# A change to a kernel

A Trainium2 kernel in raw Bass. Each change is traced through the code before it is run; then its result is given, and at the end why.

## The inputs

From the reference program:

~~~python
D_MODEL = 1024
BATCH = 1
SEQ = 1024
DEPTH = 1
DEC_BATCH = 8
DEC_SEQ = 1
PAST_LEN = 8192
PAGE_SIZE = 128
D_MIX = D_MODEL
ATTN_WIDTH = D_MIX // 2
S5_WIDTH = D_MIX - ATTN_WIDTH
HEAD_DIM = 64
V_DIM = 2 * HEAD_DIM
N_HEADS = ATTN_WIDTH // V_DIM
ROT_DIM = HEAD_DIM // 4
ROPE_THETA = 500000.0
Q_BLOCK = 128
S5_GROUP = 16
S5_GROUPS = S5_WIDTH // S5_GROUP
S5_STATE = 64
N_GROUPS_MOE = 4
EXP_PER_GROUP = 8
N_EXPERTS = N_GROUPS_MOE * EXP_PER_GROUP
TOP_K_IN_GROUP = 2
D_EXPERT = D_MODEL // 4
PROJ_COLS = 2 * N_HEADS * HEAD_DIM * 2 + N_HEADS * V_DIM + S5_WIDTH
EPS = 1e-5
NEG_INF = -1e30
kernel_name = "hymba_diffattn_s5_hmoe_step"
~~~

The reference program's inputs, by name, type and shape:

~~~text
x_prompt: float32 [1, 1024, 1024]
x_sample: float32 [8, 1, 1024]
cache_k: float32 [1, 640, 128, 8, 64]
cache_v: float32 [1, 640, 128, 4, 128]
state_s5_re: float32 [1, 8, 32, 64]
state_s5_im: float32 [1, 8, 32, 64]
page_table: int32 [8, 64]
ln1_g: float32 [1, 1024]
w_in: float32 [1, 1024, 2048]
lambda_q1: float32 [1, 64]
lambda_k1: float32 [1, 64]
lambda_q2: float32 [1, 64]
lambda_k2: float32 [1, 64]
subln_g: float32 [1, 128]
s5_a_re: float32 [1, 32, 64]
s5_a_im: float32 [1, 32, 64]
s5_log_dt: float32 [1, 32]
s5_b_re: float32 [1, 32, 64, 16]
s5_b_im: float32 [1, 32, 64, 16]
s5_c_re: float32 [1, 32, 16, 64]
s5_c_im: float32 [1, 32, 16, 64]
s5_d: float32 [1, 512]
w_glu: float32 [1, 512, 512]
b_glu: float32 [1, 512]
w_out: float32 [1, 1024, 1024]
ln2_g: float32 [1, 1024]
w_router_group: float32 [1, 1024, 4]
b_router_group: float32 [1, 4]
w_router_expert: float32 [1, 4, 1024, 8]
b_router_expert: float32 [1, 4, 8]
w_gate: float32 [1, 32, 1024, 256]
w_up: float32 [1, 32, 1024, 256]
w_down: float32 [1, 32, 256, 1024]
ln_f_g: float32 [1024]
~~~

## The kernel

This version passes the check below. Parts that the changes do not touch are left out, as marked.

~~~python
import numpy as np
import concourse.bass as bass
from concourse import mybir
from contextlib import ExitStack
SEQ, NB, D = 1024, 8, 1024
TT = SEQ + NB
KD = D // 128
NT = SEQ // 128
H, HD, VD = 4, 64, 128
QKW = 2 * H * HD
PROJ = 4 * QKW
NPAGE, PG = 64, 128
POOL = NB * NPAGE * 5 // 4
RING = 16
GRP = 8
TURNS = NPAGE // RING
SPP = 4
NPASS = NB // SPP
UPB = NPAGE // GRP
# ... lines 20 to 46 left out
QP = 4
PARTS = GRP // QP
def psum_keys(unit):
    k, a = unit[0], unit[1:]
    first = len(a) > 1 and a[-1] == 0
    return {
        "stats": [(("ss",), 2)], "dqkv": [(("dp",), 1)], "dprep": [(("rep",), 2), (("dqt",), 1)],
        "u": [(("u",) + a[:2], 1)] if first else [],
        "k": [(("k",) + a[:1], 1)] if first else [], "kt": [(("kT",) + a, 1)],
        "v": [(("v",) + a[:1], 1)] if first else [],
        "q": [(("q",) + a[:1], 1)] if first else [], "qt": [(("qT",) + a, 1)],
# ... lines 58 to 63 left out
        "out": [(("o",) + a[:2], 1)] if first or a == (NT,) else [],
# ... lines 65 to 68 left out
def streams():
    dec = []
    for x in range(NPASS):
        for t in range(TURNS):
            for g in range(2):
                for y in range(SPP):
                    dec += [(("K", x, t, g, y, p), 0.98, [(("ov", SPP * x - 1), 0.8)] if x else []) for p in range(PARTS)]
        dec += [(("m1", x), 0.8, [(dec[-1][0], 0.9)]), (("m2", x), 0.3, [(("m1", x), 3.3)]),
                (("m3", x), 0.3, [(("m2", x), 1.0)]), (("pt", x), 2.3, [(("m3", x), 3.2)])]
        for y in range(SPP):
            b = SPP * x + y
            for t in range(TURNS):
                for g in range(2):
# ... lines 82 to 85 left out
                    dec += [(("V", x, y, t, g, p), 0.98, []) for p in range(1, PARTS)]
            dec.append((("ov", b), 0.4, [(("V", x, y, TURNS - 1, 1, PARTS - 1), 1.5)]))
# ... lines 88 to 91 left out
    half = 3.56
    proj = []
    for n in range(4):
        for a in range(2):
            proj += [(("u", n, a, f), half, []) for f in range(2)]
    for i in range(NT):
        proj += [(("k", i, f), half, []) for f in range(2)]
        if i:
            proj.append((("kt", i - 1), 0.6, [(("k", i - 1, 1), 3.5)]))
    proj.append((("v", 0, 0), half, []))
    proj.append((("kt", NT - 1), 0.6, [(("k", NT - 1, 1), 3.5)]))
    proj.append((("v", 0, 1), half, []))
    for i in range(1, NT):
        proj += [(("v", i, f), half, []) for f in range(2)]
    qs = []
    for i in range(NT):
        x = [(("qt", i - 2), 1.5)] if i >= 2 else [(("v", NT - 1, 1), 0)]
        qs += [(("q", i, 0), half, x), (("q", i, 1), half, [])]
    qt = [(("qt", i), 0.6, [(("q", i, 1), 3.5)] + ([(("S", i - 1, H - 1), 0)] if i else [])) for i in range(NT)]
    S, C, T, O = [], [], [], []
    heads = [(i, h) for i in range(NT) for h in range(H)]
    for n, (i, h) in enumerate(heads):
# ... lines 114 to 136 left out
    for n in range(4):
        late += [(("glu", n, a), half, [(("ld1",), 14.0)]) for a in range(2)]
# ... lines 139 to 141 left out
    for i in range(NT):
        x = [(("ld3",), 9.0), (("glu", 4, 0), 2.5), (("ot", NT - 1), 1.0)]
        late += [(("out", i, a, f), half, x) for a in range(2) for f in range(2)]
# ... lines 145 to 152 left out
def hold(unit):
    k, w = unit[0], 0.128 * (unit[1] + 1) if len(unit) > 1 else 0
    return {"S": 3.0 + 3.0 * w, "T": 0.5 + 0.8 * w, "O": 0.5, "pt": 1.3, "bY": 5.0, "bP": 1.5, "bK": 1.6,
            "bX": 0.8, "q": 0.8, "k": 0.8, "v": 0.8, "hT": 1.5, "out": 1.0}.get(k, 1.0)
def make_plan():
# ... lines 158 to 161 left out
    land, gone, due = [0.0] * (RING // QP), [], 0.0
    kept, never = {}, 1e9
    def place(unit):
        p, spots = nxt, []
        for key, n in psum_keys(unit):
# ... lines 167 to 171 left out
    while True:
        heads = []
        for rank, k in enumerate(lists):
            if at[k] < len(lists[k]):
                unit, cost, after = lists[k][at[k]]
                if all(x in end for x, _ in after):
                    ready = max([end[x] + lag for x, lag in after] + [0.0])
                    if unit[0] in "KV":
                        ready = max(ready, land[len(gone)] + 0.3, due)
                    ready = max([ready] + [free[b] for p, n in place(unit)[1] for b in range(p, p + n)])
# ... lines 182 to 186 left out
        unit, cost, _ = lists[k][at[k]]
        at[k] += 1
        t = max(t, ready) + cost
        end[unit] = t
        nxt, spots = place(unit)
        for p, n in spots:
            for b in range(p, p + n):
                free[b] = t + hold(unit)
                later = ("bG",) + unit[1:] if unit[0] == "bY" else unit[:-1] + (1,) if unit[0] in HALVES and len(unit) > 2 else None
# ... lines 196 to 198 left out
        for b in kept.get(unit, []):
            free[b] = t + 1.0
        if unit[0] in "KV":
            gone.append(t)
            land.append(max(land[-1], t + PAGE_LAG) + PAGE_US)
            due = max(due + PACE, t - 2 * PARTS * PACE)
        assert t < never
        plan.append(unit)
    return plan
def banks(plan):
    spot, held, count, p = {}, [None] * BANKS, [0] * BANKS, 0
    for unit in plan:
        for key, n in psum_keys(unit):
# ... lines 212 to 219 left out
def hymba_step(nc, io):
# ... lines 221 to 226 left out
    for unit in PLAN:
        if unit[0] in ("stats", "dout", "hn") or (unit[0] == "O" and unit[2] == H - 1):
            POW[unit] = len(POW)
    ctx = ExitStack()
    with ctx:
        def sb(name, shape, dt=f32):
            return ctx.enter_context(nc.sbuf_tensor(name, shape, dt))
        def sem(name):
            return ctx.enter_context(nc.semaphore(name))
# ... lines 236 to 244 left out
        ring = sb("ring", [128, RING, 512])
        dv = sb("dv", [NB, QKW])
        qpad = sb("qpad", [128, H, NB, 32])
        knT = sb("knT", [128, H, NB])
        sall = sb("sall", [128, TURNS, 512])
# ... lines 250 to 252 left out
        wmap = sb("wmap", [128, SPP + 1, H])
# ... lines 254 to 326 left out
        R = [region(b, SEQ, "p (t n) -> p t n", t=NT) for b in (21504, 22528)]
# ... lines 328 to 330 left out
        xmf, ringf = xm[:, :, :].rearrange("p k n -> p (k n)"), ring[:, :, :].rearrange("p a n -> p (a n)")
        WX = [region(21504, 6144), ringf[:, 0:6144], region(9216, 6144), xmf[:, 0:6144]]
        Wgu = [w[:, 0:4096].rearrange("p (k n) -> p k n", k=KD) for w in WX]
        Wdn = [w[:, 4096:6144].rearrange("p (k n) -> p k n", k=2) for w in WX]
        hg = [qpad[:, :, :, :].rearrange("p h b n -> p (h b n)"), ringf[:, 6144:7168]]
        hgT = [x.rearrange("p (k n) -> p k n", k=KD) for x in (region(28280, 1024), xmf[:, 6144:7168])]
        yb = [region(15360 + 1024 * s, 1024) for s in range(2)]
        tg, he, heT_ = ([region(17408 + 512 * a + 256 * s, 256) for s in range(2)] for a in range(3))
        lnf = region(19456, D)
        yg = [[w[:, 2048 * s + 1024 * c:2048 * s + 1024 * c + 1024] for c in range(2)]
              for w in (WX[2], WX[0], WX[3]) for s in range(3)]
        SC = ctx.enter_context(nc.psum_tensor("SC", [128, 512], f32))
        OD = ctx.enter_context(nc.psum_tensor("OD", [128, 512], f32))
        nkP, mxT, mbP, lP, aP = OD[0:32, 0:NB], OD[0:1, 128:256], OD[:, 256:257], OD[:, 257:258], OD[:, 260:264]
        WA = ctx.enter_context(nc.psum_tensor("WA", [128, 512 * BANKS], f32))
        W = [WA[:, 1024 * i:1024 * i + 1024] for i in range(3)]
        ps_full = [sem(f"ps_full{i}") for i in range(BANKS)]
        ps_free = [sem(f"ps_free{i}") for i in range(BANKS)]
        s_cst, s_lamv, s_lam = sem("s_cst"), sem("s_lamv"), sem("s_lam")
        s_wk = [sem(f"s_wk{k}") for k in range(KD)]
        s_xk = [sem(f"s_xk{k}") for k in range(KD)]
        s_pg = [sem(f"s_pg{k}") for k in range(RING // QP)]
        s_pgfree = sem("s_pgfree")
        s_tab = sem("s_tab")
        s_sq, s_sqread, s_xg, s_rstd, s_rep = sem("s_sq"), sem("s_sqread"), sem("s_xg"), sem("s_rstd"), sem("s_rep")
        s_dq, s_drope, s_dst, s_qbd = sem("s_dq"), sem("s_drope"), sem("s_dst"), sem("s_qbd")
        s_u = sem("s_u")
        s_k, s_q, s_v, s_kr, s_qr, s_kT, s_qT = (sem(x) for x in (
            "s_k", "s_q", "s_v", "s_kr", "s_qr", "s_kT", "s_qT"))
        s_kst = [sem(f"s_kst{n}") for n in range(2)]
        s_vst = sem("s_vst")
        s_mx, s_exp, s_comb, s_ATs, s_att = sem("s_mx"), sem("s_exp"), sem("s_comb"), sem("s_ATs"), sem("s_att")
        s_ms, s_rs = sem("s_ms"), sem("s_rs")
        s_mix = sem("s_mix")
        s_score, s_evac, s_nk, s_m1, s_mT, s_mrep, s_mb, s_nb, s_pexp = (sem(x) for x in (
            "s_score", "s_evac", "s_nk", "s_m1", "s_mT", "s_mrep", "s_mb", "s_nb", "s_pexp"))
        s_l, s_lP, s_ptw, s_pv, s_o4, s_aP, s_ad, s_ad2, s_dmix = (sem(x) for x in (
            "s_l", "s_lP", "s_ptw", "s_pv", "s_o4", "s_aP", "s_ad", "s_ad2", "s_dmix"))
        s_ust = [sem(f"s_ust{n}") for n in range(2)]
        s_dve5, s_act5, s_ld5, s_uz, s_u5, s_Td, s_h0, s_dk = (sem(x) for x in (
            "s_dve5", "s_act5", "s_ld5", "s_uz", "s_u5", "s_Td", "s_h0", "s_dk"))
        s_pA, s_pB, s_pt5, s_ks, s_Xs, s_scan, s_sqy, s_gx, s_g5, s_y5, s_yst = (sem(x) for x in (
            "s_pA", "s_pB", "s_pt5", "s_ks", "s_Xs", "s_scan", "s_sqy", "s_gx", "s_g5", "s_y5", "s_yst"))
        s_zt, s_mix2, s_wl, s_wo, s_x1 = (sem(x) for x in ("s_zt", "s_mix2", "s_wl", "s_wo", "s_x1"))
        s_xo, s_sq2, s_h2, s_h2T = (sem(x) for x in (
            "s_xo", "s_sq2", "s_h2", "s_h2T"))
        s_hst = [sem(f"s_hst{n}") for n in range(2)]
        s_fx = sem("s_fx")
        s_rexp, s_rex2, s_oh, s_lst, s_route = (sem(x) for x in ("s_rexp", "s_rex2", "s_oh", "s_lst", "s_route"))
        m_w = [sem(f"m_w{n}") for n in range(4)]
        m_hg = [sem(f"m_hg{n}") for n in range(2)]
        m_st = [sem(f"m_st{n}") for n in range(2)]
        m_sd = [sem(f"m_sd{n}") for n in range(2)]
        m_T, m_hT, m_gu, m_th, m_he, m_heT, m_heS, m_y, m_ys = (sem(x) for x in (
            "m_T", "m_hT", "m_gu", "m_th", "m_he", "m_heT", "m_heS", "m_y", "m_ys"))
        s_stored = sem("s_stored")
        s_row, s_col = sem("s_row"), sem("s_col")
        f_g = s_xk + [sem("f_gd")]
        f_gf, f_x, f_sq, f_ms, f_rs, f_out, f_st = (sem(x) for x in (
            "f_gf", "f_x", "f_sq", "f_ms", "f_rs", "f_out", "f_st"))
        def slot(*key):
            p, n = SPOT[key][0:2]
            return WA[:, 512 * p:512 * p + 512 * n]
        def filled(*key):
            return ps_full[SPOT[key][0]], SPOT[key][2]
        def full_sem(*key):
            return ps_full[SPOT[key][0]]
        def free_sem(*key):
            return ps_free[SPOT[key][0]]
        def vacant(eng, *key):
            for p, count in SPOT[key][3]:
                eng.wait_ge(ps_free[p], count)
        def ytile(y):
            return tqv[:, y, :, :]
        def ypsum(n, y):
            return slot("Y", n, y).rearrange("p (e c) -> p e c", e=2)[:, :, 0:2 * (NC + NB)]
        block = ctx.enter_context(nc.Block())
        @block.sync
        def _(sp):
            sp.dma_start(ptab[:, :], io["page_table"]).then_inc(s_tab, 16)
            for k in range(KD):
                sp.dma_start(xm[:, k, :], io["xT"][k, :, :]).then_inc(s_xk[k], 16)
                for n, w in enumerate((w_q, w_k, w_v, w_u)):
# ... lines 414 to 438 stand in the diff
            sp.wait_ge(s_route, 1)
            weights(slice(0, 1), 0)
            sp.wait_ge(s_pgfree, RING // QP + NB * 2 * NPAGE // QP)
            weights(slice(1, 2), 1)
            sp.wait_ge(*filled("o", NT))
            weights(slice(2, 3), 2)
            weights(slice(3, 4), 3)
            n4 = sp.value_load(plan_t[0:1, MAXT:MAXT + 1], min_val=NE // 4, max_val=MAXT // 4)
            with sp.Fori(1, n4) as q:
                for v in range(4):
                    e = sp.value_load(plan_t[0:1, bass.ds(4 * q + v, 1)], min_val=0, max_val=NE - 1)
                    sp.wait_ge(m_y, 4 * q + (v - 3))
                    weights(bass.ds(e, 1), v)
            sp.wait_ge(s_stored, 1)
            for i in range(NT):
                for c in range(2):
                    sp.dma_start(yg[i][c], io["y_scratch"][SEQ * c + 128 * i:SEQ * c + 128 * i + 128, :]).then_inc(f_g[i], 16)
            for i in range(NT + 1):
                sp.wait_ge(f_out, i + 1)
                if i < NT:
                    sp.dma_start(io["y_p"][i, :, :], x1[:, i, :]).then_inc(f_st, 16)
                else:
                    sp.dma_start(io["y_s"], x1[0:NB, NT, :]).then_inc(f_st, 16)
            sp.wait_ge(f_st, 16 * (NT + 1))
        @block.gpsimd
        def _(gp):
            gp.dma_start(consts[:, :], io["consts"]).then_inc(s_cst, 16)
            gp.dma_start(colw[:, :], io["colw"]).then_inc(s_cst, 16)
            gp.dma_start(rope[:, :, :], io["rope"]).then_inc(s_cst, 16)
            gp.dma_start(br[:, :], io["b_r"].partition_broadcast(128)).then_inc(s_cst, 16)
            gp.dma_start(wr[:, :, :], io["w_r"]).then_inc(s_cst, 16)
            gp.dma_start(bglu[:, :], io["b_glu"]).then_inc(s_cst, 16)
            gp.dma_start(lamv[:, :, :], io["lamv"].partition_broadcast(128)).then_inc(s_lamv, 16)
            gp.dma_start(par, io["s5_par"]).then_inc(s_ld5, 16)
            gp.dma_start(bc, io["s5_bc"]).then_inc(s_ld5, 16)
            def stats():
                gp.memset(qpad[:, :, :, :], 0.0).then_inc(s_qbd, 1)
                gp.wait_ge(s_cst, 96)
                root(rstd[:, :], ("stats",))
            def root(x, key):
                gp.wait_ge(s_ms, POW[key] + 1)
                gp.tensor_tensor(x, x, consts[0:x.shape[0], C_NH:C_NH + 1].to_broadcast(list(x.shape)), ALU.pow).then_inc(s_rs, 1)
            def O(i, h):
                if h == H - 1:
                    root(st[:, 24:28], ("O", i, h))
            def dout():
                root(st[0:32, 30:31], ("dout",))
            def dqkv():
                gp.wait_ge(s_drope, 1)
                gp.dma_start(io["v_s"], dv[:, :]).then_inc(s_dst, 16)
                gp.dma_start(io["k_s"], qk[0:NB, QKW:2 * QKW]).then_inc(s_dst, 16)
            def dprep():
                gp.wait_ge(*filled("dqt"))
                gp.memset(U[:, :, 0:NB], 0.0)
                gp.memset(U[:, :, NB + NC:UC], 0.0)
                gp.drain().then_inc(s_uz, 1)
                gp.wait_ge(s_qbd, 2)
                gp.dma_start(io["us_scratch"].rearrange("n p b -> p n b"), usT).then_inc(s_dst, 16)
            def u(n, a, f):
                if a == 1 and f == 1:
                    gp.wait_ge(s_u, 2 * n + 2)
                    gp.dma_start(io["u_scratch"][n, :, :, :], ustage[n % 2]).then_inc(s_ust[n % 2], 16)
                    if n == 3:
                        gp.memset(T5, 0.0).then_inc(s_uz, 1)
            def k(i, f):
                if f == 1:
                    gp.wait_ge(s_kr, i + 1)
                    gp.dma_start(io["k_p"][i, :, :], kbuf[i % 2]).then_inc(s_kst[i % 2], 16)
            def v(i, f):
                if f == 1:
                    gp.wait_ge(s_v, i + 1)
                    gp.dma_start(io["v_p"][i, :, :], V[:, i, :]).then_inc(s_vst, 16)
            def bU(n):
                if n:
                    gp.wait_ge(*filled("Y", n - 1, 1))
                else:
                    gp.wait_ge(s_dst, 48)
                    gp.wait_ge(s_uz, 2)
                gp.wait_ge(s_ust[n % 2], 16 * (n // 2 + 1))
                src = io["u_scratch"][n, :, :, :].rearrange("(g h) s c -> h g s c", h=W5)
# ... lines 519 to 573 left out
            def gather(q, v):
                gp.indirect_dma_start(hg[v % 2][0:CAP, :], None, io["h2_scratch"],
                                      bass.IndirectOffsetOnAxis(ap=idc[0:CAP, v:v + 1], axis=0))\
                    .then_inc(m_hg[v % 2], 16)
            def scatter(q, v):
                gp.wait_ge(m_ys, 4 * q + (v + 1))
                gp.dma_start(io["y_dec"][bass.ds(4 * NB * q + NB * v, NB), :], yb[v % 2][CAP:128, :]).then_inc(m_sd[v % 2], 16)
                gp.indirect_dma_start(io["y_scratch"], bass.IndirectOffsetOnAxis(ap=idc[0:CAP, 4 + v:5 + v], axis=0),
# ... lines 582 to 590 left out
            for unit in PLAN:
                if unit[0] in todo:
                    todo[unit[0]](*unit[1:])
            gp.wait_ge(s_pgfree, RING // QP + NB * 2 * NPAGE // QP)
# ... lines 595 to 609 left out
            for c in range(2):
                gp.indirect_dma_start(yg[NT][c][0:NB, :], None, io["y_dec"][0:NE * NB, :],
                                      bass.IndirectOffsetOnAxis(ap=rows[0:NB, c:c + 1], axis=0)).then_inc(f_g[NT], 16)
# ... lines 613 to 626 left out
        def _(act):
# ... lines 628 to 633 left out
            def dqkv():
                act.wait_ge(*filled("dp"))
                for n, out in enumerate((qk[0:NB, 0:QKW], qk[0:NB, QKW:2 * QKW], dv[:, :], du)):
# ... lines 637 to 698 left out
                    act.drain().then_inc(free_sem("S", i, h, c), 1)
# ... lines 700 to 712 left out
            def K(x, t, g, y, p):
                if y < SPP - 1 or p < PARTS - 1:
                    return
                if t == 0 and g == 0 and x:
                    act.wait_ge(s_pv, SPP * x)
                act.wait_ge(s_score, 2 * (TURNS * x + t) + g + 1)
                act.activation(sall[:, t, 256 * g:256 * g + 256], (SC, OD)[g][:, 0:256],
# ... lines 720 to 799 left out
            for unit in PLAN:
                if unit[0] in todo:
                    todo[unit[0]](*unit[1:])
# ... lines 803 to 806 left out
            def turned(q, v):
                act.wait_ge(m_heT, 4 * q + (v + 1))
                act.activation(heT_[v % 2], (SC, OD)[v % 2][:, 0:256], ACT.Copy, scale=0.5).then_inc(m_heS, 1)
            def store(q, v, first=False):
                act.wait_ge(m_y, 4 * q + (v + 1))
                if not (first and v < 2):
# ... lines 813 to 815 left out
            def step(q, v, first=False, last=False):
# ... lines 817 to 819 left out
                store(q, v, first)
# ... lines 821 to 824 left out
            for v in range(4):
                step(0, v, first=True)
# ... lines 827 to 842 left out
        def _(dve):
# ... lines 844 to 878 left out
            def stats():
# ... lines 880 to 886 left out
                dve.tensor_copy(sumrow[:, SEQ:TT], SC[0:1, 0:NB])
# ... lines 888 to 890 left out
                dve.scalar_tensor_tensor(wmap[:, 0:SPP, :].rearrange("p y h -> p (y h)"), consts[:, C_M1:C_M1 + SPP * H],
                                         lamt[:, 7:8], consts[:, C_M0:C_M0 + SPP * H], MUL, ADD)
                dve.drain()
                dve.wait_ge(s_col, 1)
                mean_sq(rstd[:, 0:NT], OD[:, 0:NT], D)
                mean_sq(rstd[0:NB, NT:NT + 1], OD[0:NB, NT:NT + 1], D)
# ... lines 897 to 914 left out
            def dprep():
# ... lines 916 to 918 left out
                for h in range(H):
                    for c in range(2):
                        for y in range(SPP):
                            dve.tensor_copy(qpad[64 * c:64 * c + 64, h, y::SPP, 8 * y + 2 * h + c],
                                            src[64 * c:64 * c + 64, 0, h, y::SPP])
# ... lines 924 to 994 left out
            def m1(x):
# ... lines 996 to 1001 left out
                dve.wait_ge(s_evac, 2 * TURNS * (x + 1))
# ... lines 1003 to 1022 left out
            def ov(b):
                x, y = divmod(b, SPP)
# ... lines 1025 to 1029 left out
                dve.tensor_copy(o4s[:, :], SC[:, :])
                dve.tensor_scalar(wmap[:, SPP, :], wmap[:, y, :], mrow[:, 4:5], None, MUL)
# ... lines 1032 to 1330 left out
            def pick_b(lo, hi):
# ... lines 1332 to 1338 left out
                for c, hot in enumerate((hot1, hot2)):
# ... lines 1340 to 1474 left out
            for unit in PLAN:
                if unit[0] in todo:
                    todo[unit[0]](*unit[1:])
            def silu(q, v, more=True):
                gu = W[2][:, 512 * (v % 2):512 * (v % 2) + 512]
                if more:
                    dve.tensor_copy(idc[:, v:v + 1], ids[:, bass.ds(4 * q + (v + 4), 1)])
                dve.wait_ge(m_th, 4 * q + (v + 1))
                dve.tensor_copy(idc[:, 4 + v:5 + v], dst[:, bass.ds(4 * q + v, 1)])
# ... lines 1484 to 1537 left out
        def _(pe):
            def mm(out, lhsT, rhs, first=True, last=True, **kw):
                return pe.matmul(out, lhsT, rhs, start=first, stop=last, **kw)
            def stats():
                pe.nop().then_inc(s_pgfree, RING // QP)
                pe.wait_ge(s_cst, 96)
                for k in range(KD):
                    pe.wait_ge(s_sq, k + 1)
                    for out, c0, c1 in ((slot("ss")[:, 0:512], 0, 512), (slot("ss")[:, 512:SEQ], 512, SEQ),
                                        (SC[:, 0:NB], SEQ, TT)):
                        last = mm(out, ones, sq[:, k % 2, c0:c1], k == 0, k == KD - 1)
# ... lines 1549 to 1552 left out
                for t in range(NT + 1):
                    cols = sumrow[:, 128 * t:128 * t + 128] if t < NT else sumrow[:, SEQ:TT]
                    last = mm(OD[0:(NB if t == NT else 128), t:t + 1], cols, ones[0:1, 0:1], True, True,
                              skip_group_check=True)
                last.then_inc(s_col, 1)
            def dqkv():
                pe.wait_ge(s_xg, KD)
                vacant(pe, "dp")
                for k in range(KD):
                    pe.wait_ge(s_wk[k], 64)
                    for n, w in enumerate((w_q, w_k, w_v, w_u)):
                        last = mm(slot("dp")[32 * n:32 * n + NB, 0:512], xm[:, k, SEQ:TT], w[:, k, :], k == 0, k == KD - 1)
                last.then_inc(full_sem("dp"), 1)
            def dprep():
                pe.wait_ge(s_rep, 1)
                vacant(pe, "rep")
                for i in range(NT):
                    last = mm(slot("rep")[:, 128 * i:128 * i + 128], ones, diag[:, i, :])
# ... lines 1571 to 1573 left out
                for j in range(3 * H):
                    src = qk[0:NB, 128 * j:128 * j + 128] if j < 2 * H else du[:, 128 * (j - 2 * H):128 * (j - 2 * H) + 128]
                    last = pe.transpose(slot("dqt")[:, NB * j:NB * j + NB], src, ident[0:NB, 0:NB])
                last.then_inc(full_sem("dqt"), 1)
            def u(n, a, f):
                if f == 0:
                    vacant(pe, "u", n, a)
                for k in range(4 * f, 4 * f + 4):
                    last = mm(slot("u", n, a)[:, :], w_u[:, k, 128 * n:128 * n + 128], xm[:, k, 512 * a:512 * a + 512],
                              k == 0, k == KD - 1)
                if f == 1:
                    last.then_inc(full_sem("u", n, a), 1)
            def product(key, w, i, f):
                if f == 0:
                    vacant(pe, key, i)
                for k in range(4 * f, 4 * f + 4):
                    last = mm(slot(key, i)[:, :], xm[:, k, 128 * i:128 * i + 128], w[:, k, :], k == 0, k == KD - 1)
                if f == 1:
                    last.then_inc(full_sem(key, i), 1)
            def k_(i, f):
                product("k", w_k, i, f)
            def v(i, f):
                product("v", w_v, i, f)
            def q(i, f):
                product("q", w_q, i, f)
            def kt(i):
                pe.wait_ge(s_kr, i + 1)
                vacant(pe, "kT", i)
                for j in range(H):
                    last = pe.transpose(slot("kT", i)[:, 128 * j:128 * j + 128], kbuf[i % 2][:, 128 * j:128 * j + 128], ident)
                last.then_inc(full_sem("kT", i), 1)
            def qt(i):
                pe.wait_ge(s_qr, i + 1)
                vacant(pe, "qT", i)
                for j in range(H):
                    last = pe.transpose(slot("qT", i)[:, 128 * j:128 * j + 128], kbuf[i % 2][:, 128 * j:128 * j + 128], ident)
                last.then_inc(full_sem("qT", i), 1)
            def S(i, h):
                w = 128 * (i + 1)
                pe.wait_ge(s_qT, i + 1)
                pe.wait_ge(s_kT, i + 1)
                for c in range(2):
                    vacant(pe, "S", i, h, c)
                    for a in range(0, w, 512):
                        b = min(w, a + 512)
                        last = mm(slot("S", i, h, c)[:, a:b], qT[64 * c:64 * c + 64, h, :],
                                  kT[64 * c:64 * c + 64, h, a:b])
                    last.then_inc(full_sem("S", i, h, c), 1)
            def T(i, h):
                n = H * i + h
                pe.wait_ge(s_comb, n + 1)
                vacant(pe, "AT", i, h)
                for j in range(i + 1):
                    last = pe.transpose(slot("AT", i, h)[:, 128 * j:128 * j + 128],
                                        P[:, n % 2, 0, 128 * j:128 * j + 128], ident)
                last.then_inc(full_sem("AT", i, h), 1)
            def O(i, h):
                n = H * i + h
                vacant(pe, "O", i, h)
                pe.wait_ge(s_ATs, n + 1)
                pe.wait_ge(s_v, i + 1)
                for j in range(i + 1):
                    last = mm(slot("O", i, h)[:, 0:VD], P[:, n % 2, 1, 128 * j:128 * j + 128],
                              V[:, j, VD * h:VD * h + VD], j == 0, j == i)
                last.then_inc(full_sem("O", i, h), 1)
            def ot(i):
                pe.wait_ge(s_att, i + 1)
                vacant(pe, "oT", i)
                for h in range(H):
                    last = pe.transpose(slot("oT", i)[:, 128 * h:128 * h + 128], att[:, 128 * h:128 * h + 128], ident)
                last.then_inc(full_sem("oT", i), 1)
            def landed(x, unit, half, p):
                pe.wait_ge(s_pg[PARTS * half + p], 16 * QP * (SPP * UPB * x + unit // 2 + 1))
            def K(x, t, g, y, p):
                if t + g + y + p == 0:
                    pe.wait_ge(s_qbd, 2)
                    pe.wait_ge(s_rstd, 1)
                    if x:
                        pe.wait_ge(s_ad, SPP * x)
                landed(x, 2 * SPP * t + SPP * g + y, y % 2, p)
# ... lines 1654 to 1662 stand in the diff
                    return
                last.then_inc(s_score, 1)
                pe.wait_ge(s_score, 2 * (TURNS * x + t) + g + 1)
                pe.nop().then_inc(s_pgfree, 1)
            def m1(x):
                pe.wait_ge(s_evac, 2 * TURNS * (x + 1))
                for y in range(SPP):
                    for h in range(H):
                        last = mm(nkP, qpad[:, h, SPP * x + y, :], knT[:, h, :], h + y == 0, h == H - 1 and y == SPP - 1)
                last.then_inc(s_nk, 1)
            def m2(x):
                pe.wait_ge(s_m1, x + 1)
                pe.transpose(mxT, mrow[:, 0:1], ident).then_inc(s_mT, 1)
            def m3(x):
                pe.wait_ge(s_mrep, x + 1)
                mm(mbP, mrep[:, :, :].rearrange("a j e -> a (j e)"), ones[0:1, 0:1]).then_inc(s_mb, 1)
            def pt(x):
                pe.wait_ge(s_pexp, x + 1)
                for n in range(4):
                    vacant(pe, "PT", x, n)
                    for j in range(4):
                        last = pe.transpose(slot("PT", x, n)[:, 128 * j:128 * j + 128],
                                            sall[:, n, 128 * j:128 * j + 128], ident)
                    last.then_inc(full_sem("PT", x, n), 1)
                vacant(pe, "PTn", x)
                pe.transpose(slot("PTn", x)[0:NB, 0:128], snew[:, :], ident).then_inc(full_sem("PTn", x), 1)
                pe.wait_ge(s_l, x + 1)
                mm(lP, consts[:, C_SUM:C_SUM + 128], mrow[:, 2:3]).then_inc(s_lP, 1)
            def Vv(x, y, r, g, p):
                if r + g + p == 0:
                    if y:
                        pe.wait_ge(s_o4, SPP * x + y)
                    else:
                        pe.wait_ge(s_ptw, x + 1)
                landed(x, SPP * UPB + UPB * y + 2 * r + g, g, p)
                for j in range(QP * p, QP * p + QP):
                    t, q, c = j // 2, j % 2, j % 4
                    blk = sall[:, r, 256 * g + 128 * q:256 * g + 128 * q + 128]
                    last = mm(SC[32 * c:32 * c + 32, :], blk[:, 32 * t:32 * t + 32], ring[:, GRP * g + j, :],
                              r == 0 and g == 0 and j < 4, r == TURNS - 1 and g == 1 and j >= 4 and c > 0,
                              skip_group_check=True)
                last.then_inc(s_pgfree, 1)
                if r == TURNS - 1 and g == 1 and p == PARTS - 1:
                    mm(SC[0:32, :], ptn[:, 0:32], dv[:, :], False, True, skip_group_check=True).then_inc(s_pv, 1)
            def ov(b):
                pe.wait_ge(s_o4, b + 1)
                for h in range(H):
                    last = mm(aP[:, h:h + 1], o4s[:, 128 * h:128 * h + 128], wmap[:, SPP, h:h + 1])
                last.then_inc(s_aP, 1)
            def dout():
                pe.wait_ge(s_ad2, 1)
                vacant(pe, "dss")
                mm(slot("dss")[0:32, 0:1], aD2[:, :, :].rearrange("p h b -> p (h b)"), ones[:, 0:1])\
                    .then_inc(full_sem("dss"), 1)
            def dout2():
                pe.wait_ge(s_ad2, 2)
                vacant(pe, "drep")
                mm(slot("drep")[:, 0:H * NB], ones[0:32, :], dg32).then_inc(full_sem("drep"), 1)
            def bP(n):
                pe.wait_ge(s_pA, n + 1)
                vacant(pe, "pt", n)
                for q in range(8):
                    m, j = divmod(q, JQ)
                    last = pe.transpose(slot("pt", n)[:, 128 * q:128 * q + 128],
                                        PB[:, m, j, :, :].rearrange("p r h -> p (r h)"), ident)
                last.then_inc(full_sem("pt", n), 1)
            def bK(n):
                pe.wait_ge(s_pB, n + 1)
                vacant(pe, "kk", n)
                for j in range(JQ):
                    for e in range(2):
                        p = slice(64 * e, 64 * e + 64)
                        c = 512 * e + 128 * j
                        for m, C in enumerate((CLr, CLn)):
                            last = mm(slot("kk", n)[:, c:c + 128], Bt[p, m, j, :, :].rearrange("p s h -> p (s h)"),
                                      C[p, j, 0:CH, :].rearrange("p s h -> p (s h)"), m == 0, m == 1)
                last.then_inc(full_sem("kk", n), 1)
            def bX(n, j):
                pe.wait_ge(s_u5, 16 * (CH + 3) * (n + 1))
                pe.wait_ge(s_pt5, n + 1)
                vacant(pe, "X", n, j)
                w = NC + NB
                for m in range(2):
                    for e in range(2):
                        last = mm(slot("X", n, j)[64 * e:64 * e + 64, w * m:w * m + w], PT5[:, m, j, 64 * e:64 * e + 64],
                                  U[:, 4 * e + j, NB:UC], skip_group_check=True)
                last.then_inc(full_sem("X", n, j), 1)
            def bY(n, y):
                pe.wait_ge(s_scan, n + 1)
                pe.wait_ge(s_uz, n + 3)
                pe.wait_ge(s_Td, 16 * CH * (n + 1))
                vacant(pe, "Y", n, y)
                w = NC + NB
                for l in range(2):
                    for e in range(2):
                        j = 2 * y + l
                        g = 4 * e + j
                        p = slice(64 * e, 64 * e + 64)
                        o = slot("Y", n, y)[:, 512 * e + w * l:512 * e + w * l + w]
                        mm(o, T5[:, g, :], U[:, g, 0:w], True, False, skip_group_check=True)
                        mm(o, CLr[p, j, 1:CH + 1, :].rearrange("p s h -> p (s h)"), Hs[p, 0, j, 0:w], False, False,
                           skip_group_check=True)
                        last = mm(o, CLn[p, j, 1:CH + 1, :].rearrange("p s h -> p (s h)"), Hs[p, 1, j, 0:w], False, True,
                                  skip_group_check=True)
                last.then_inc(full_sem("Y", n, y), 1)
            def glu(n, a):
                pe.wait_ge(s_wl, 16 * (2 * NQ + 1))
                vacant(pe, "z", n, a)
                if n < 4:
                    for k in range(4):
                        last = mm(slot("z", n, a)[:, :], wglu[:, k, 128 * n:128 * n + 128],
                                  yT[:, k, 512 * a:512 * a + 512], k == 0, k == 3)
                else:
                    for m in range(4):
                        for k in range(4):
                            last = mm(slot("z", n, a)[:, NB * m:NB * m + NB], wglu[:, k, 128 * m:128 * m + 128],
                                      yT[:, k, SEQ:TT], k == 0, k == 3)
                last.then_inc(full_sem("z", n, a), 1)
            def out_(i, a=0, f=0):
                if f == 0:
                    pe.wait_ge(s_wo, 32)
                    pe.wait_ge(s_mix, NT)
                    pe.wait_ge(s_mix2, 9)
                if i == NT:
                    pe.wait_ge(s_dmix, 1)
                    vacant(pe, "o", i)
                    for k in range(KD):
                        for c in range(4):
                            last = mm(slot("o", i)[32 * c:32 * c + NB, 0:256], xm[:, k, SEQ:TT],
# ... lines 1792 to 1796 left out
                for k in range(4 * f, 4 * f + 4):
                    last = mm(slot("o", i, a)[:, :], xm[:, k, 128 * i:128 * i + 128],
# ... lines 1799 to 1809 left out
            def r_(i):
# ... lines 1811 to 1813 left out
                for k in range(KD):
                    x = h2T[:, i % 2, k, :] if i < NT else hgT[0][:, k, CAP:128]
                    last = mm(slot("r", i)[0:r, 0:36], x, wr[:, k, :], k == 0, k == KD - 1)
                last.then_inc(full_sem("r", i), 1)
            def rank_():
# ... lines 1819 to 1821 left out
                mm(rank, consts[:, C_UP:C_UP + 128], OHs.rearrange("p t e -> p (t e)"), True, False,
                   skip_group_check=True)
                for i in range(NT):
                    n = NT - i
                    last = mm(rank[:, 32 * (i + 1):288], ones, OHs[:, i:i + 1, :].to_broadcast([128, n, NE]),
                              False, i == NT - 1, skip_group_check=True)
                last.then_inc(full_sem("rank"), 1)
            def ids_():
                pe.wait_ge(s_lst, 2)
                vacant(pe, "ids")
                for c in range(2):
                    for i in range(NT):
                        last = mm(slot("ids")[:, 0:MAXT], R[c][:, i, :], TO[c][:, i, :], c + i == 0,
# ... lines 1835 to 1857 left out
            for unit in PLAN:
                if unit[0] in todo:
                    todo[unit[0]](*unit[1:])
            def gate_up(q, v):
                pe.wait_ge(m_w[v % 4], 32 * q + 32 * (v // 4 + 1))
                pe.wait_ge(m_hT, 4 * q + (v + 1))
                for k in range(KD):
                    last = mm(W[2][:, 512 * (v % 2):512 * (v % 2) + 512], hgT[v % 2][:, k, :], Wgu[v % 4][:, k, :],
                              k == 0, k == KD - 1)
                last.then_inc(m_gu, 1)
            def turn_he(q, v):
                pe.wait_ge(m_he, 4 * q + (v + 1))
                for k in range(2):
                    last = pe.transpose((SC, OD)[v % 2][:, 128 * k:128 * k + 128], he[v % 2][:, 128 * k:128 * k + 128],
                                        ident)
                last.then_inc(m_heT, 1)
            def down(q, v, first=False):
                pe.wait_ge(m_heS, 4 * q + (v + 1))
                if not (first and v == 0):
                    pe.wait_ge(m_ys, 4 * q + v)
                for a in range(2):
                    for k in range(2):
                        last = mm(W[1][:, 512 * a:512 * a + 512], heT_[v % 2][:, 128 * k:128 * k + 128],
                                  Wdn[v % 4][:, k, 512 * a:512 * a + 512], k == 0, k == 1)
                last.then_inc(m_y, 1)
            def step(q, v, first=False, last=False):
# ... lines 1884 to 1888 left out
                if first and v == 0:
                    settled(2, 3)
                down(q, v, first)
# ... lines 1892 to 1898 left out
            for v in range(4):
                step(0, v, first=True)
# ... lines 1901 to 1905 left out
def constants():
# ... lines 1907 to 1913 left out
    for x in range(NPASS):
        c[:, C_NEG + NB * x:C_NEG + NB * x + NB] = np.where(SPP * x + p[:, None] % 32 // 8 == np.arange(NB), 0.0, NEG)
    for y in range(SPP):
# ... lines 1917 to 1997 left out
~~~

## The check

Each version is built for the chip and then run in the instruction-level simulator with its race detector on. The run must end, and the outputs must be finite and agree with the reference within bounds. A version can fail by a data race, a semaphore race, a deadlock, NaN or inf, wrong values, a read of memory that it has not written, or a refusal by the build. The simulator fills memory that was never written with NaN and refuses most reads of bytes that still belong to an earlier tile.

## Change 1, to the kernel above

~~~diff
--- before.py
+++ after.py
@@ -414,25 +414,25 @@
                     sp.dma_start(w[:, k, :], io["w_in"][n, k, :, :]).then_inc(s_wk[k], 16)
             sp.wait_ge(s_tab, 16)
             page_regs = [ctx.enter_context(sp.register(f"page{j}")) for j in range(GRP)]
-            def eight(cache, first, unit, half):
+            def eight(cache, first, unit, half, order):
                 sp.load(page_regs, ptab[0:1, bass.ds(first, GRP)])
                 pages = [sp.snap(x, min_val=0, max_val=POOL - 1) for x in page_regs]
-                for j, page in enumerate(pages):
-                    if j % QP == 0:
-                        sp.wait_ge(s_pgfree, unit * PARTS + (j // QP + 1))
-                    sp.dma_start(ring[:, GRP * half + j, :], cache[bass.ds(page, 1), :, :]
-                                 .rearrange("a p n -> p (a n)")).then_inc(s_pg[PARTS * half + j // QP], 16)
+                for n, j in enumerate(order):
+                    if n % QP == 0:
+                        sp.wait_ge(s_pgfree, unit * PARTS + (n // QP + 1))
+                    sp.dma_start(ring[:, GRP * half + j, :], cache[bass.ds(pages[j], 1), :, :]
+                                 .rearrange("a p n -> p (a n)")).then_inc(s_pg[PARTS * half + n // QP], 16)
             with sp.Fori(0, NPASS) as x:
                 with sp.Fori(0, TURNS) as t:
                     for g in range(2):
                         for y in range(SPP):
                             eight(io["cacheK"], x * (SPP * NPAGE) + t * RING + (NPAGE * y + GRP * g),
-                                  x * (2 * SPP * UPB) + t * (2 * SPP) + (SPP * g + y), y % 2)
+                                  x * (2 * SPP * UPB) + t * (2 * SPP) + (SPP * g + y), y % 2, (0, 2, 4, 6, 1, 3, 5, 7))
                 with sp.Fori(0, SPP) as y:
                     with sp.Fori(0, TURNS) as t:
                         for g in range(2):
                             eight(io["cacheV"], x * (SPP * NPAGE) + y * NPAGE + t * RING + GRP * g,
-                                  x * (2 * SPP * UPB) + y * UPB + t * 2 + (SPP * UPB + g), g)
+                                  x * (2 * SPP * UPB) + y * UPB + t * 2 + (SPP * UPB + g), g, range(GRP))
             def weights(e, v):
                 sp.dma_start(Wgu[v], io["w_gu"][e, :, :, :].rearrange("a p k n -> p (a k) n")).then_inc(m_w[v], 16)
                 sp.dma_start(Wdn[v], io["w_dn"][e, :, :, :].rearrange("a p k n -> p (a k) n")).then_inc(m_w[v], 16)
@@ -1654,9 +1654,9 @@
                 if t and y + p == 0:
                     pe.wait_ge(s_evac, 2 * (TURNS * x + t) + g - 1)
                 for h in range(H):
-                    for c in range(2 * p, 2 * p + 2):
-                        last = mm((SC, OD)[g][32 * c:32 * c + 32, 0:256], qpad[:, h, SPP * x + y, :],
-                                  ring[:, GRP * (y % 2) + 2 * c:GRP * (y % 2) + 2 * c + 2, 128 * h:128 * h + 128],
+                    for c in range(4):
+                        last = mm((SC, OD)[g][32 * c:32 * c + 32, 128 * p:128 * p + 128], qpad[:, h, SPP * x + y, :],
+                                  ring[:, GRP * (y % 2) + 2 * c + p, 128 * h:128 * h + 128],
                                   h + y == 0, h == H - 1 and y == SPP - 1, skip_group_check=True)
                 if y < SPP - 1 or p < PARTS - 1:
                     last.then_inc(s_pgfree, 1)
~~~

### Trace

**Step 1. The hunks in order.**
- SP, `eight`: gains `order`. The loop variable `n` now drives the wait on `s_pgfree` and the choice of `s_pg[PARTS * half + n // QP]`, while `j` still picks the ring slot `GRP * half + j` and `pages[j]`.
- SP, K caller: passes order `(0, 2, 4, 6, 1, 3, 5, 7)`.
- SP, V caller: passes `range(GRP)`.
- PE, `K`: every part now visits all four quadrants `c`, writes columns `128 * p : 128 * p + 128` of SC or OD, and reads the single slot `GRP * (y % 2) + 2 * c + p`. The start and stop conditions are unchanged.

**Step 2. Shapes and key placement.**
Previously quadrant c received slots 2c and 2c+1 as 256 columns, so slot 2c+p filled columns 128p to 128p+127. The new code gives slot 2c+p to the same columns. `lhsT` is [128, 32], `rhs` is [128, 128] and the output is [32, 128] at partition 32c. The score layout read by `act.activation(sall[:, t, 256 * g:256 * g + 256], (SC, OD)[g][:, 0:256], ...` is therefore kept, and the operands are legal.

**Step 3. Do the K reads wait for the right pages?**
Part 0 reads slots 0, 2, 4, 6 of its half, and part 1 reads 1, 3, 5, 7. SP loads n=0..3 as pages 0, 2, 4, 6 on `s_pg[2*half]`, and n=4..7 as 1, 3, 5, 7 on `s_pg[2*half+1]`.
PE waits in `landed`: `pe.wait_ge(s_pg[PARTS * half + p], 16 * QP * (SPP * UPB * x + unit // 2 + 1))`. Unit 0 needs 64, which is four DMAs of 16. Unit 30 needs 64*16 = 1024, and the half has had 16 units by then. Full counts arrive, so arrival is covered within K.

**Step 4. Slot reuse, K after K.**
`pe.nop().then_inc(s_pgfree, RING // QP)` starts the count at 4. Unit u, part q, waits for 2u+q+1.
- Unit 0: values 1 and 2, met by the initial 4.
- Unit 2: 5 and 6. Value 5 means that unit 0 part 0 is finished, freeing even slots of half 0, and the new part 0 writes the even slots. Value 6 frees the odd slots, which part 1 writes.
- Unit 31: 63 and 64, unit 29's two parts, both of half 1.

From K to K, the set released equals the set overwritten.

**Step 5. Slot reuse where K gives way to V. Is the set still the same?**
For x=0 the first V call has unit `SPP * UPB + g` = 32, half g=0, and order 0..7. At n=0 it waits for `s_pgfree` >= 65. That is 4 + 60 + 1: units 0 to 29 complete, and unit 30 part 0 complete.
Unit 30 is t=3, g=1, y=2, so it is half 0. Its part 0 read slots 0, 2, 4, 6. Its part 1 reads `GRP * 0 + 2 * c + 1`, which is slots 1, 3, 5, 7, and is released only by the next increment, to 66.
After 65, SP issues DMAs into slots 0, 1, 2, 3 with no further wait, because the next one comes at n=4. Slots 1 and 3 are thus overwritten while PE may still be reading, or be about to read, them in K(0,3,1,2,1).

Could something else order them? SP issues only `sp.load`, the register snaps and these DMAs between the waits. PE's part 1 waits on `s_pg[1]`, and the V DMAs of n=0..3 increment `s_pg[0]`, so neither side waits for the other. Nor does the wait for 65 cover the landing of unit 30's odd pages: those DMAs write slots 1 and 3 too, and the DMA page of the Trainium skill says that DMAs are ordered only by a completed semaphore wait. This is an unordered write against a read, and write against write.

**Step 6. The second half, and the way back from V to K.**
Unit 33 (half 1) waits for 67, which is unit 31 part 0, and then writes slots 8 to 11, of which 9 and 11 are read by unit 31 part 1: the same conflict.
At x=1, K unit 64 waits for 129, meaning V unit 62 part 0 is done. V part 0 reads j=0..3, and the K order writes 0, 2, 4, 6; slots 4 and 6 still belong to V unit 62 part 1. So the boundary conflicts in both directions. Inside V the order is contiguous on both sides and closes.

**Step 7. PSUM start flags.**
`h + y == 0` is true for each p. With y=0:
- p=0, h=0 starts quadrant c, columns 0:128; h=1..3 accumulate.
- p=1, h=0 starts the same quadrant of the same bank, columns 128:256.

The PSUM page of the Trainium skill says that a start clears the written bits of the whole 2 KiB bank over the written quadrants, not only of the output's columns. So the bits of columns 0:128 are cleared and the data stays. `streams` lists p inside y, so K(x,t,g,1,0) comes next: its h=0 matmul has start False, finds clear bits and overwrites.
`qpad` has nonzero columns only at `8 * y + 2 * h + c`, so for y=1 the rows 0..7 of each quadrant are written as zeros. The scores of sequences with y=0 on even pages become 0, for every x, t and g. Before the change each part owned its own quadrants (c in 2p, 2p+1), so no start reached the other part. `skip_group_check=True` is present, so the simulator's group check is passed by. This gives finite wrong decode values, certain on every schedule.

**Step 8. Remaining counts.**
Each K part still makes one `s_pgfree` increment, through the matmul or, at y=3 p=1, through the `nop` behind the `s_score` wait. The total of RING // QP + NB * 2 * NPAGE // QP used by `weights` is unchanged. `s_score` and `s_evac` are untouched, so no deadlock appears. Each ring semaphore gets new increments only after PE has waited out the preceding unit's, so no semaphore race is seen there.

**Step 9. Weighing.**
There are two faults. The wrong scores are certain, but they show only when outputs are compared after the run. The unordered ring accesses at the K to V boundary arise from missing order and are there on every schedule, and the race detector meets them during the run. The forecast is that a data race on `ring` slots 1 and 3 is reported first, with wrong values behind it if that report did not come.

Verdict before the run: it fails with a data race (chance of passing: 2 in 100).

### Result

The version failed with a data race.

~~~text
RaceCondition: Single-core race (core 0)
WRITE(ring) without proper synchronization with prior op READ(ring) which is PE instruction #1370, but this WRITE is only synchronized with PE instructions through #1369. The current op is SDMA packets on HWDGE queue of SP (qSPDynamicHW) engines 0,1,2,3,4,5,6,7,8,9,10,11,12,13,14,15 (#298 on engine 0).
Prior Instruction I-6916 :  PE Matmult wait:S[s_pg1]>=1024 out=[dt.float32@OD_set+128:[[512, 32], [1, 128]]] in=[dt.float32@ring_set+512:[[8192, 128], [1, 128]], dt.float32@qpad_set+64:[[1024, 128], [1, 32]]] start_tensor_calc=False stop_tensor_calc=False tile_size=(128, 32) tile_position=(0, 0) 
Current Instruction I-765 :  SP DMACopy out=[dt.float32@ring_set+512:[[8192, 128], [1, 512]], R64[SP_bcreg0_lo:SP_bcreg0_hi]] in=[dt.float32@in_cacheV_set:R[SP_tmp_763][[512, 128], [1, 512]], R64[SP_bcreg0_lo:SP_bcreg0_hi]] queue=qSPDynamicHW mode=Copy oob_is_err=True cce_op=AluOpType.bypass single_packet=False ant_dge_precooked=True  update:S[s_pg0]+=16
~~~

## Trying a fix

Step 5 found it: `ring_set+512` is slot 1, read behind `s_pg1>=1024` by unit 30 part 1 and overwritten by unit 32's cacheV DMA on `s_pg0`. Give V the even/odd split on SP and PE, closing step 6 too; start each score quadrant once, for step 7.

~~~diff
--- before.py
+++ after.py
@@ -433,5 +433,5 @@
                         for g in range(2):
                             eight(io["cacheV"], x * (SPP * NPAGE) + y * NPAGE + t * RING + GRP * g,
-                                  x * (2 * SPP * UPB) + y * UPB + t * 2 + (SPP * UPB + g), g, range(GRP))
+                                  x * (2 * SPP * UPB) + y * UPB + t * 2 + (SPP * UPB + g), g, (0, 2, 4, 6, 1, 3, 5, 7))
             def weights(e, v):
                 sp.dma_start(Wgu[v], io["w_gu"][e, :, :, :].rearrange("a p k n -> p (a k) n")).then_inc(m_w[v], 16)
@@ -1658,5 +1658,5 @@
                         last = mm((SC, OD)[g][32 * c:32 * c + 32, 128 * p:128 * p + 128], qpad[:, h, SPP * x + y, :],
                                   ring[:, GRP * (y % 2) + 2 * c + p, 128 * h:128 * h + 128],
-                                  h + y == 0, h == H - 1 and y == SPP - 1, skip_group_check=True)
+                                  h + y + p == 0, h == H - 1 and y == SPP - 1 and p == PARTS - 1, skip_group_check=True)
                 if y < SPP - 1 or p < PARTS - 1:
                     last.then_inc(s_pgfree, 1)
@@ -1696,5 +1696,5 @@
                         pe.wait_ge(s_ptw, x + 1)
                 landed(x, SPP * UPB + UPB * y + 2 * r + g, g, p)
-                for j in range(QP * p, QP * p + QP):
+                for j in range(p, GRP, PARTS):
                     t, q, c = j // 2, j % 2, j % 4
                     blk = sall[:, r, 256 * g + 128 * q:256 * g + 128 * q + 128]
~~~

Every `s_pgfree` count now releases the same four slots that the next DMAs write, at K to V and V to K alike; no count changes. In V, j = 0 to 3 still starts its quadrant before j + 4 adds. In K, part 1's first write finds clear bits and overwrites. The remaining risk is the flags: columns 0:128 get no stop of their own, but `rank_` sets its stop in the same way, also with `skip_group_check=True`. Chance of passing: 90 in 100.

The patched version passed the check.

The pass confirms that the patched version as a whole meets the check; it was not run on a chip. The patch cures the race, since K and V now release and overwrite the same even or odd slots, with no wait added. It gives up V's contiguous page order, and each V part now covers two column quadrants instead of four. No run tested the flag hunk alone, so the need for it and its stop condition are not proven separately.

## Why change 1 failed

The deciding rule comes from the code. Above the initial 4, each value of `s_pgfree` says that the parts up to a certain one are finished, so after a wait for it SP may overwrite only slots that no later part still has to read. In the original kernel K part p read slots 4p to 4p+3, and V part p did too, so the loading order and both reading orders agreed.

A chip could be harmed too: the Trainium skill's architecture page calls unsynchronised access to the same memory a real hazard, and V rows could replace K rows before the score matmul. Not run there.

The trace in hindsight. The forecast of a data race was right, and step 5 decided it. The conflicts of step 6, unit 33 after 67 and K unit 64 after 129, recount correctly but were not reported, as the run stopped at the first pair. Its count of 129, and the claim of the fix for V to K, assume that the left-out lines of `streams` plan part 0 of each V unit before part 1.

Step 7's second fault was never compared, as the run stopped at the race before the outputs were checked. The patched version lacks it, since `h + y + p == 0` starts each quadrant once for each `x`, `t` and `g`.

To carry over. When a change regroups which ring slots a release count stands for, compare the released set with the overwritten set inside each phase and at each hand-over between phases that share the ring, in both directions. When parts then share a PSUM bank and quadrant, recheck which matmul carries the start flag.
